# Hybrid layer step: paged attention, causal convolution and routed mixture of experts

A Trainium2 kernel in raw Bass, and a series of changes to it. Each change is traced through the code, then its result is given.

The kernel runs one layer for a 512-token prompt and 8 sample tokens, with a queue of instructions per engine and semaphores between the queues. Attention and convolution parts are interleaved with the paged-cache steps of the samples, and the tail parts `part_l`, `part_w` and `part_r` add the output projection and route each token to 4 of 32 experts. The Pool engine writes a slot table, and for each expert block gathers up to 128 rows into `xg` and scatters the results into `y_rows` by indirect DMA. The PE multiplies with weight chunks streamed by the `sp` queue, the scalar and vector engines evacuate PSUM, and counts such as `gathered`, `xt_full`, `w_used`, `y_copied` and `y_scattered` order the blocks. At the end `sp` loads `y_rows` and `x2_rows` back for the final sum.

## The inputs

The reference program's inputs, by name, type and shape:

~~~text
x_prompt: float32 [1, 512, 1024]
x_sample: float32 [8, 1, 1024]
cache_k: float32 [1, 320, 128, 4, 2, 64]
cache_v: float32 [1, 320, 128, 4, 128]
state_conv: float32 [1, 8, 30, 512]
page_table: int32 [8, 32]
norm1_w: float32 [1, 1024]
w_in: float32 [1, 1024, 2560]
q_norm_w: float32 [1, 64]
k_norm_w: float32 [1, 64]
lambda_q1: float32 [1, 64]
lambda_k1: float32 [1, 64]
lambda_q2: float32 [1, 64]
lambda_k2: float32 [1, 64]
subln_w: float32 [1, 128]
conv_w: float32 [1, 31, 512]
conv_b: float32 [1, 512]
conv_ln_g: float32 [1, 512]
conv_ln_b: float32 [1, 512]
w_out: float32 [1, 1024, 1024]
norm2_w: float32 [1, 1024]
router_w: float32 [1, 1024, 32]
router_b: float32 [1, 32]
w_gate_up: float32 [1, 32, 1024, 2048]
b_gate_up: float32 [1, 32, 2048]
w_down: float32 [1, 32, 1024, 1024]
b_down: float32 [1, 32, 1024]
~~~

## The kernel

This version passes the check below. Parts that the changes do not touch are left out, as marked.

~~~python
import math
import numpy as np
import concourse.bass as bass
from concourse import mybir
from contextlib import ExitStack
P = 128
D = 1024
KT = D // P
SEQ, NB = 512, 8
TOK = SEQ + NB
TILES = SEQ // P
H, C, QD, VD = 4, 2, 64, 128
HC = H * C
AW = H * VD
CH = 512
CT = CH // P
TAPS = 31
PAGES, PAGE = 32, 128
GP = 2
NG = PAGES // GP
RING = 4
IN_COLS = 2560
E, TOPK, F = 32, 4, 1024
PAIRS = TOK * TOPK
CAP = P
OVF = PAIRS // CAP
BLOCKS = E + OVF
TCOLS = BLOCKS + 1
UNUSED = 1 << 20
LIMIT, ALPHA = 7.0, 1.702
EPS = 1e-6
NEG = -1e30
SM_SCALE = QD ** -0.5
LAM_INIT = 0.8 - 0.6 * math.exp(0.0)
class Chain:
    def __init__(self, eng, sem, base=0):
        self.eng, self.sem, self.base, self.n = eng, sem, base, 0
    def link(self, ins):
        self.n += 1
        ins.then_inc(self.sem, 1)
        self.eng.wait_ge(self.sem, self.base + self.n)
def hybrid_step(nc, x_prompt, x_sample, cache_k, cache_v, state_conv, page_table, norm1_w, w_in,
# ... lines 43 to 46 left out
                h2_rows, x2_rows, y_rows, q_rows, s_new_rows, slot_table):
    fp32, bf16, i32, u32 = mybir.dt.float32, mybir.dt.bfloat16, mybir.dt.int32, mybir.dt.uint32
    ACT = mybir.ActivationFunctionType
    ALU = mybir.AluOpType
    X = mybir.AxisListType.X
    ctx = ExitStack()
    with ctx:
        def sb(name, shape, dt=fp32):
            return ctx.enter_context(nc.sbuf_tensor(name, shape, dt))
        def sem(name):
            return ctx.enter_context(nc.semaphore(name))
        SLOT = 4096
# ... lines 59 to 71 left out
        a_T = rot[:, SEQ:2 * SEQ]
        v_tok = sb("v_tok", [P, TILES, AW])
        u_tok = sb("u_tok", [P, CH])
        q_T = sb("q_T", [P, H, SEQ])
        k_T = sb("k_T", [P, H, SEQ])
        u_T = sb("u_T", [P, CT, TAPS - 1 + SEQ])
        mix = sb("mix", [P, 2 * H * TOK])
        mix_T = mix[:, :].rearrange("p (k n) -> p k n", k=2 * H)
        sext = mix[:, H * TOK:H * TOK + CT * NB * TAPS].rearrange("p (c b j) -> p c b j", c=CT, b=NB)
        norm_b = sb("norm_b", [P, D])
        q_b = sb("q_b", [P, 2, AW])
# ... lines 83 to 121 left out
        iota_o = sb("iota_o", [P, OVF + 1])
        pages_sb = sb("pages_sb", [1, NB * PAGES], i32)
        route = q_T[:, 2:4, :].rearrange("p a n -> p (a n)")
        onehot = route[:, 0:640].rearrange("p (t k e) -> p t k e", t=TILES + 1, k=TOPK)
# ... lines 126 to 130 left out
        gsum = k_T[:, 0, 480:480 + E]
        cnt = k_T[:, 0, 384:480].rearrange("p (a e) -> p a e", e=E)
        r_b = sb("r_b", [P, E])
        iota_e = sb("iota_e", [P, E])
        logit = sb("logit", [P, E])
        top8 = sb("top8", [P, 8])
        idx8 = sb("idx8", [P, 8], u32)
        idxf = sb("idxf", [P, 8])
        gates = sb("gates", [P, TILES + 1, TOPK])
        rankk = sb("rankk", [P, TILES + 1, TOPK])
        PS = [ctx.enter_context(nc.psum_tensor(f"bank{i}", [P, 512], fp32)) for i in range(8)]
        A, T, U, O, M, S7 = PS[0:2], PS[2:4], PS[4], PS[5], PS[6], PS[7]
        bd = q_T[0:E, 0:2, :].rearrange("p a n -> p (a n)")
        g_act = q_T[:, 0, :]
        u_act = q_T[:, 1, :]
        s_act = q_T[:, 2, :]
        act_tok = q_T[:, 3, :]
        act_T = k_T[:, 0:2, :].rearrange("p a (b n) -> p (a b) n", n=P)
        y_sb = k_T[:, 2:4, :].rearrange("p a n -> p (a n)")
        xg = h_tok
        hg_T = h_T
        b_stage = mix[0:96, 0:2 * F]
        b_split = u_T[:, :, :].rearrange("p a n -> p (a n)")[:, 0:F].bitcast(bf16)
        sel = v_tok[:, 0, 0:P // 2].bitcast(bf16)
        pick3 = v_tok[:, 0, 64:64 + E // 2].bitcast(bf16)
        slots = v_tok[:, 1, 0:TCOLS].bitcast(i32)
        slot_tok = v_tok[:, 1, 64:64 + TCOLS].bitcast(i32)
        g_idx = v_tok[:, 1, 128:129].bitcast(i32)
        y_idx = v_tok[:, 1, 129:130].bitcast(i32)
        fill_i = v_tok[:, 1, 130:130 + TCOLS].bitcast(i32)
        e_tab = v_tok[0:1, 1, 192:192 + TCOLS].bitcast(i32)
        n_ovf = v_tok[0:1, 1, 250:251].bitcast(i32)
        addr = v_tok[:, 2, 0:20].bitcast(i32)
        pair_id = v_tok[:, 2, 32:52].bitcast(i32)
        tA = v_tok[:, 3, 0:64]
        tB = v_tok[:, 3, 64:128]
        tC = v_tok[:, 3, 128:192]
        big = y_sb[:, 0:(TILES + 1) * TOPK * E].rearrange("p (t e) -> p t e", e=E)
        out_rows = [wts[:, n * 8192:n * 8192 + 5 * D] for n in range(2)]
        ORDER = [("P", 0), ("C", 0)] + [(kind, s) for s in range(1, TILES + 1) for kind in "PQ"] + \
                [(kind, s) for s in range(1, TILES + 1) for kind in "LWR"] + \
                [("O", 0), ("L", 0), ("W", 0), ("R", 0)]
        USES = {"P": (5, 5, 1), "C": (0, 4, 0), "Q": (8, 5, 0), "L": (0, 0, 0), "W": (2, 0, 0), "R": (2, 2, 1),
                "O": (0, 0, 0)}
        TAIL = [1, 2, 3, 4, 0]
        base, a, t, h = {}, 0, 0, 0
        for part in ORDER:
            base[part] = (a, t, h)
            da, dt_, dh = USES[part[0]]
            if part == ("P", 0):
                dt_ = 3
            a, t, h = a + da, t + dt_, h + dh
        def rows_of(s):
            return NB if s == 0 else P
        def tail_no(s):
            return TAIL.index(s)
        x_rows = [x_sample[:, 0, :]] + [x_prompt[0, n * P:(n + 1) * P, :] for n in range(TILES)]
        row0 = [SEQ] + [n * P for n in range(TILES)]
        v_rows = [conv_tmp[0:NB, :]] + [v_tok[:, n, :] for n in range(TILES)]
        kc = cache_k[0].rearrange("n p h c d -> n p (h c d)")
        vc = cache_v[0].rearrange("n p h d -> n p (h d)")
        new_k_rows = [new_k_s[0, :, 0].rearrange("b h c d -> b (h c d)")] + \
                     [new_k_p[0, 0, n * P:(n + 1) * P].rearrange("b h c d -> b (h c d)") for n in range(TILES)]
        new_v_rows = [new_v_s[0, :, 0].rearrange("b h d -> b (h d)")] + \
                     [new_v_p[0, 0, n * P:(n + 1) * P].rearrange("b h d -> b (h d)") for n in range(TILES)]
# ... lines 196 to 217 left out
        (mean_done, zc_done, zsq_done, var_done, vr_done, zn_done, ez_done, mix_done, x2_done, h2_out,
         logits_done, logit_read, gexp_done, gexp_ask, gate_done, rank_done, rank_read, gT_done, gT_copied,
         bd_in, rw_in, x2_out) = [sem(n) for n in (
             "mean_done", "zc_done", "zsq_done", "var_done", "vr_done", "zn_done", "ez_done", "mix_done",
             "x2_done", "h2_out", "logits_done", "logit_read", "gexp_done", "gexp_ask", "gate_done",
             "rank_done", "rank_read", "gT_done", "gT_copied", "bd_in", "rw_in", "x2_out")]
        (ot_done, otsq_done, otss_done, otr_done) = [sem(n) for n in ("ot_done", "otsq_done", "otss_done",
                                                                      "otr_done")]
        (counts_done, addr_done, table_zeroed, table_written, table_in, meta_out, meta_in, bias_in,
         bias_split, fill_done, idx_done, gathered, y_scattered, pair_done) = [sem(n) for n in (
             "counts_done", "addr_done", "table_zeroed", "table_written", "table_in", "meta_out", "meta_in",
             "bias_in", "bias_split", "fill_done", "idx_done", "gathered", "y_scattered", "pair_done")]
        (xt_full, xt_copied, gu_full, gclip_done, sig_done, act_done, at_full, at_copied, y_full, y_copied,
         sel_done) = [sem(n) for n in ("xt_full", "xt_copied", "gu_full", "gclip_done", "sig_done",
# ... lines 232 to 235 left out
        def after(eng, s, value):
            if isinstance(value, int) and value <= 0:
                return
            eng.wait_ge(s, value)
        def t_view(bank, n):
            return bank[:, :].rearrange("p (i n) -> p i n", n=P)[:, :, 0:n]
        H_PARTS = [p for p in ORDER if USES[p[0]][2]]
        def after_h_tok_read(eng, part):
            no = base[part][2]
            if no:
                k = base[H_PARTS[no - 1]][1] + 1
                eng.wait_ge(t_full[k % 2], k // 2 + 1)
                if H_PARTS[no - 1][0] == "R":
                    eng.wait_ge(h2_out, 16 * (tail_no(H_PARTS[no - 1][1]) + 1))
        def after_h_T_read(eng, part):
            no = base[part][2]
            if no:
                kind, s = H_PARTS[no - 1]
                if kind == "P":
                    k = base[(kind, s)][0] + 4
                    eng.wait_ge(a_full[k % 2], k // 2 + 1)
                else:
                    eng.wait_ge(logits_done, tail_no(s) + 1)
        def filled(full, k):
            return full[k % 2], k // 2 + 1
        SLOTS_OF_STEP = [2 if g % 4 == 3 else 1 for g in range(NG)]
        V_OF_STEP = {3: (0, 1), 4: (2, 3), 5: (4, 5), **{g: (g,) for g in range(6, NG)}}
        def run_with_samples(step, mixer):
            for b in range(-1, NB):
                for g in range(NG):
                    step(b, g)
                    for _ in range(SLOTS_OF_STEP[g]):
                        next(mixer, None)
            for _ in mixer:
                pass
        w_slot = [wts[:, n * SLOT:(n + 1) * SLOT] for n in range(6)]
        CHUNK_SLOT = [2, 3, 4, 5, 0, 1]
# ... lines 273 to 275 left out
        def _(sp):
# ... lines 277 to 281 left out
            def load_pages(ring, full, cache, used, first_page, r, need):
                if need is not None:
                    sp.wait_ge(used, need)
                for p in range(GP):
                    page = sp.value_load(pages_sb[0:1, bass.ds(first_page + p, 1)],
                                         min_val=0, max_val=cache.shape[0] - 1)
                    sp.dma_start(ring[:, r, p, :],
                                 cache[bass.ds(page, 1)].rearrange("a p n -> (a p) n")).then_inc(full[r], 16)
            def load_q(b, even):
                sp.dma_start(q_b[:, 0 if even else 1, :],
                             q_rows[bass.ds(b, 1), :].rearrange("a n -> (a n)").partition_broadcast(P)
                             ).then_inc(qb_in, 16)
            def load_k(b, four, r, first=False):
                g = four * RING + r
                load_pages(k_ring, k_full, kc, kred_done, b * PAGES + g * GP, r,
                           None if first else b * NG + (g + 1 - RING))
            def load_v(b, four, r, first=False):
                g = four * RING + r
                load_pages(v_ring, v_full, vc, pv_done, b * PAGES + g * GP, r,
                           None if first else b * NG + (g + 1 - RING))
            def step(b, first=False, last=False):
                for half in range(2):
                    if first and half == 0:
# ... lines 305 to 317 left out
            load_q(0, True)
            load_q(1, False)
            for r in range(RING):
                load_k(0, 0, r, True)
# ... lines 322 to 332 left out
            def load_chunk(c, e):
                if c < 4:
                    half, kq = c // 2, c % 2
                    for part in range(2):
                        n0 = part * F + half * 512
                        src = w_gate_up[0][bass.ds(e, 1), kq * 512:(kq + 1) * 512, n0:n0 + 512].rearrange(
                            "a (k p) n -> (a p) k n", p=P)
                        sp.dma_start(gu_chunk[c][:, :, part, :], src).then_inc(w_full[c], 16)
                else:
                    q = c - 4
                    src = w_down[0][bass.ds(e, 1), q * 512:(q + 1) * 512, :].rearrange(
                        "a (k p) n -> (a p) k n", p=P)
                    sp.dma_start(dn_chunk[q], src).then_inc(w_full[c], 16)
            k, n = filled(a_full, base[("P", TILES)][0] + 4)
            sp.wait_ge(k, n)
            for c in range(3):
                load_chunk(c, 0)
            sp.wait_ge(kred_done, NB * NG)
            load_chunk(3, 0)
            k, n = filled(a_full, base[("W", 0)][0] + 1)
            sp.wait_ge(k, n)
            for c in range(4, 6):
                load_chunk(c, 0)
            with sp.Fori(1, E) as i:
                for c in range(6):
                    sp.wait_ge(w_used[c], i)
                    load_chunk(c, i)
            sp.wait_ge(meta_out, 1)
            n = sp.value_load(n_ovf[0:1, 0:1], min_val=0, max_val=OVF)
            with sp.Fori(0, OVF) as j:
                with sp.If(j < n):
                    e = sp.value_load(e_tab[0:1, bass.ds(j + E, 1)], min_val=0, max_val=E - 1)
                    for c in range(6):
                        sp.wait_ge(w_used[c], j + E)
                        load_chunk(c, e)
            sp.wait_ge(y_scattered, (n + E) * 16)
            sp.wait_ge(w_used[5], n + E)
            sp.wait_ge(x2_out, 16 * (TILES + 1))
            for u, s in enumerate(TAIL):
                m, b = rows_of(s), u % 2
                if u >= 2:
                    sp.wait_ge(y_stored[b], 16 * (u // 2))
                r = row0[s]
                sp.dma_start(out_rows[b][0:m, 0:TOPK * D],
                             y_rows[r * TOPK:(r + m) * TOPK, :].rearrange("(p k) n -> p (k n)", k=TOPK)
                             ).then_inc(y_loaded[b], 16)
                sp.dma_start(out_rows[b][0:m, TOPK * D:], x2_rows[r:r + m, :]).then_inc(y_loaded[b], 16)
            for u, s in enumerate(TAIL):
                m, b = rows_of(s), u % 2
                sp.wait_ge(y_stored[b], 16 * (u // 2 + 1))
        @block.gpsimd
        def _(pool):
            V = Chain(pool, pool_step)
            V.link(nc.gpsimd.memset(ident[:, :], 0.0))
            V.link(pool.affine_select(out=ident[:, :], in_=ident[:, :], compare_op=ALU.not_equal, fill=1.0,
                                      base=0, pattern=[[-1, P]], channel_multiplier=1))
            V.link(nc.gpsimd.memset(ones[:, :], 1.0))
            V.link(pool.affine_select(out=upper[:, :], in_=ones[:, :], compare_op=ALU.is_gt, fill=0.0,
                                      base=0, pattern=[[1, P]], channel_multiplier=-1))
            V.link(nc.gpsimd.memset(cmask[:, :], 0.0))
            V.link(pool.affine_select(out=cmask[:, :], in_=cmask[:, :], compare_op=ALU.is_ge, fill=NEG,
                                      base=0, pattern=[[-1, P]], channel_multiplier=1))
            V.link(nc.gpsimd.memset(eps_c[:, :], EPS))
            V.link(nc.gpsimd.memset(u_T[:, :, 0:TAPS - 1], 0.0))
            V.link(nc.gpsimd.memset(sc[:, :, PAGES, :], NEG))
            V.link(nc.gpsimd.memset(e_pad[:, :, :], 0.0))
            V.link(pool.iota(iota_e[:, :], [[1, E]], base=0, channel_multiplier=0,
                             allow_small_or_imprecise_dtypes=True))
            V.link(nc.gpsimd.memset(cmap[:, :, :], 0.0))
            for c in range(C):
                V.link(pool.affine_select(out=cmap[:, c, :], in_=cmap[:, c, :], compare_op=ALU.not_equal,
# ... lines 404 to 406 left out
            for s in range(1, TILES + 1):
# ... lines 408 to 410 left out
                    pool.wait_ge(sample_conv_done, 1)
                    pool.wait_ge(sample_rows_out, 64)
                r = row0[s]
                z = mix_T[:, H:2 * H, r:r + P]
                for ct in range(CT):
                    V.link(nc.gpsimd.tensor_scalar(z[:, ct, :], u_T[:, ct, r:r + P], w_T[:, ct, 0:1],
                                                   vec_T[:, ct:ct + 1], ALU.mult, ALU.add))
                for j in range(1, TAPS):
                    w = w_T[:, :, j:j + 1].to_broadcast([P, CT, P])
                    V.link(nc.gpsimd.tensor_tensor(conv_tmpv, u_T[:, :, r + j:r + j + P], w, ALU.mult))
                    last = nc.gpsimd.tensor_tensor(z, z, conv_tmpv, ALU.add)
                    if j < TAPS - 1:
                        V.link(last)
                last.then_inc(conv_done, 1)
                pool.wait_ge(conv_done, s)
            k, n = filled(t_full, base[("Q", TILES)][1] + 4)
            pool.wait_ge(k, n)
            pool.wait_ge(v_out, 16 * TILES)
            V.link(pool.iota(fill_i, [[0, TCOLS]], base=UNUSED, channel_multiplier=TOPK))
            pool.dma_start(slot_table.rearrange("(p c) o -> p (c o)", c=TCOLS), fill_i).then_inc(table_zeroed, 16)
            V.link(pool.iota(pair_id.rearrange("p (t k) -> p t k", k=TOPK), [[TOPK * P, TILES + 1], [1, TOPK]],
                             base=0, channel_multiplier=TOPK))
            pool.wait_ge(table_zeroed, 16)
            pool.wait_ge(addr_done, 1)
            for u, s in enumerate(TAIL):
                m = rows_of(s)
                for kk in range(TOPK):
                    col = u * TOPK + kk
                    pool.indirect_dma_start(slot_table[:, :], bass.IndirectOffsetOnAxis(addr[0:m, col:col + 1], 0),
                                            pair_id[0:m, col:col + 1], None).then_inc(table_written, 16)
            pool.wait_ge(table_written, 16 * (TILES + 1) * TOPK)
            pool.dma_start(slots, slot_table.rearrange("(p c) o -> p (c o)", c=TCOLS)).then_inc(table_in, 16)
            last_row, last_pair = pool.to_reg(TOK - 1), pool.to_reg(PAIRS - 1)
            def gather(i, first):
                if not first:
                    pool.wait_ge(xt_full, i * 2)
                pool.wait_ge(idx_done, 1)
                V.link(nc.gpsimd.tensor_copy(g_idx, slot_tok[:, bass.ds(i, 1)]))
                pool.wait_ge(table_in, 16)
                pool.indirect_dma_start(xg[:, :], None, h2_rows[:, :], bass.IndirectOffsetOnAxis(g_idx, 0),
                                        bounds_check=last_row, oob_is_err=False).then_inc(gathered, 16)
            def scatter(i, first):
                pool.wait_ge(y_copied, i + 1)
                if not first:
                    pool.wait_ge(y_scattered, i * 16)
                pool.wait_ge(table_in, 16)
                V.link(nc.gpsimd.tensor_copy(y_idx, slots[:, bass.ds(i, 1)]))
                pool.wait_ge(table_in, 16)
                pool.indirect_dma_start(y_rows[:, :], bass.IndirectOffsetOnAxis(y_idx, 0), y_sb, None,
                                        bounds_check=last_pair, oob_is_err=False).then_inc(y_scattered, 16)
            pool.wait_ge(idx_done, 1)
            pool.wait_ge(h2_out, 16 * (TILES + 1))
            k, n = filled(t_full, base[("R", 0)][1] + 1)
            pool.wait_ge(k, n)
            gather(0, True)
            V.base, V.n = V.n, 0
            gather(1, False)
            scatter(0, True)
            start = V.base + V.n
            with pool.Fori(1, E) as i:
                V.base, V.n = i * 2 + (start - 2), 0
                gather(i + 1, False)
                scatter(i, False)
            pool.wait_ge(meta_out, 1)
            n = pool.value_load(n_ovf[0:1, 0:1], min_val=0, max_val=OVF)
            with pool.Fori(0, OVF) as j:
                with pool.If(j < n):
                    V.base, V.n = j * 2 + (start + 2 * (E - 1)), 0
                    gather(j + (E + 1), False)
                    scatter(j + E, False)
        @block.scalar
        def _(act):
            V = Chain(act, act_step)
            act.dma_start(pages_sb[:, :], page_table.rearrange("b n -> (b n)").rearrange("(a n) -> a n", a=1)
                          ).then_inc(pages_in, 16)
            for i, vec in enumerate((lambda_q1, lambda_k1, lambda_q2, lambda_k2)):
                act.dma_start(lam4[:, i, :], vec[0].partition_broadcast(P)).then_inc(lam_in, 16)
            n_in = [0]
            def small(dst, src):
                n_in[0] += 16
                act.dma_start(dst, src).then_inc(setup_in, 16)
            small(vecs[0:4, :], conv_b[0].rearrange("(c p) -> c p", p=P))
# ... lines 493 to 498 left out
            small(rope[:, 1:, :, :], rope_table[0:SEQ].rearrange("(t p) a n -> p t a n", p=P))
            small(rope[0:NB, 0, :, :], rope_table[SEQ:TOK])
            small(wqk[:, 0, :], q_norm_w[0].partition_broadcast(P))
            small(wqk[:, 1, :], k_norm_w[0].partition_broadcast(P))
# ... lines 503 to 508 left out
            def rstd(out, tmp, ss, scale, signal):
                V.link(nc.scalar.activation(tmp, ss, ACT.Ln, bias=eps_c[0:ss.shape[0], :], scale=scale))
                nc.scalar.activation(out, tmp, ACT.Exp, scale=-0.5).then_inc(signal, 1)
            def normalise(part, src, n):
                after_h_tok_read(act, part)
                V.link(nc.scalar.activation(h_tok[0:n, :], src[0:n, :], ACT.Square, accum_out=stn[0:n, 0:1]))
                rstd(stn[0:n, 2:3], stn[0:n, 1:2], stn[0:n, 0:1], 1.0 / D, rstd_done)
            def copy_t(k, dst, src, scale=1.0):
                act.wait_ge(*filled(t_full, k))
                nc.scalar.activation(dst, src, ACT.Copy, scale=scale).then_inc(t_free[k % 2], 1)
            def copy_h(part, n):
                t0 = base[part][1]
                after_h_T_read(act, part)
                for q in range(2):
                    copy_t(t0 + q, h_T[:, 4 * q:4 * q + 4, 0:n], t_view(T[(t0 + q) % 2], n))
# ... lines 524 to 626 left out
            def part_l(s):
                u, n, r = tail_no(s), rows_of(s), row0[s]
                z = mix_T[:, H:2 * H, r:r + n]
                if u:
                    act.wait_ge(x2_out, 16 * u)
                act.dma_start(x2[0:n, :], x_rows[s]).then_inc(xw_loaded, 16)
                if u == 0:
# ... lines 634 to 651 left out
            def part_w(s):
                yield from [None] * 4
            def part_r(s):
# ... lines 655 to 669 left out
                for c in range(2):
                    act.wait_ge(*filled(a_free, a0 + c))
                act.dma_start(x2_rows[r:r + n, :], x2[0:n, :]).then_inc(x2_out, 16)
                yield
            def sample_step(b, g):
                if b >= 0 and g == 2:
                    act.wait_ge(sub_done, b + 1)
                    after(act, u_all, b)
                    after(act, es_done, b)
                    nc.scalar.activation(ex[:, :, :], sc[:, b % 2, :, :], ACT.Exp, scale=SM_SCALE
                                         ).then_inc(exp_done, 1)
# ... lines 681 to 695 left out
            XB = [PS[6], PS[2]]
            AB = [PS[6], PS[7]]
            def copy_x(i, q):
                act.wait_ge(xt_full, i * 2 + (q + 1))
                nc.scalar.activation(hg_T[:, 4 * q:4 * q + 4, :], t_view(XB[q], P), ACT.Copy
                                     ).then_inc(xt_copied, 1)
# ... lines 702 to 731 left out
        def _(pe):
            def fill_a(k):
                after(pe, a_free[k % 2], k // 2)
            def fill_t(k):
                after(pe, t_free[k % 2], k // 2)
            def transposes(k, src, n, count, cols=P):
                fill_t(k)
                for i in range(count):
                    m = pe.transpose(T[k % 2][0:cols, i * P:i * P + n], src[0:n, i * cols:(i + 1) * cols],
                                     ident[0:n, 0:n])
                m.then_inc(t_full[k % 2], 1)
            def transpose_h(part, n):
                t0, hn = base[part][1], base[part][2]
                pe.wait_ge(h_done, hn + 1)
                for q in range(2):
                    transposes(t0 + q, h_tok[:, 4 * q * P:(4 * q + 4) * P], n, 4)
# ... lines 748 to 794 left out
            def values(s, h):
                t = s - 1
                k = base[("Q", s)][1] + h
                pe.wait_ge(t_free[k % 2], k // 2 + 1)
                if h == 0:
                    after(pe, on_done, t)
                for kb in range(t + 1):
                    m = nc.tensor.matmul(O[:, h * VD:(h + 1) * VD], a_T[:, kb * P:(kb + 1) * P],
                                         v_tok[:, kb, h * VD:(h + 1) * VD], start=(kb == 0), stop=(kb == t))
                m.then_inc(o_full, 1)
            def part_q(s):
# ... lines 806 to 868 left out
            def part_r(s):
# ... lines 870 to 885 left out
                for v in range(u):
                    nc.tensor.matmul(M[0:n, 288:288 + E], ones[:, 0:n], chosen[:, v, :], start=(v == 0),
                                     stop=False)
                nc.tensor.matmul(M[0:n, 288:288 + E], upper[0:n, 0:n], chosen[0:n, u, :], start=(u == 0),
                                 stop=True).then_inc(rank_done, 1)
                pe.transpose(M[0:E, 320:320 + n], gsum[0:n, :], ident[0:n, 0:n]).then_inc(gT_done, 1)
                yield
                pe.wait_ge(gT_copied, u + 1)
# ... lines 894 to 901 left out
            def sample_out(b):
                pe.wait_ge(us_done, b + 1)
                nc.tensor.matmul(S7[:, 256 + 4 * b:260 + 4 * b], us[:, :], coef[:, :], start=True, stop=True
                                 ).then_inc(ot_done, 1)
            def sample_step(b, g):
# ... lines 907 to 921 left out
                for gg in V_OF_STEP.get(g, ()):
# ... lines 923 to 927 left out
                    for p in range(GP):
                        page = gg * GP + p
                        for h in range(H):
                            m = nc.tensor.matmul(U[32 * h:32 * h + C, 0:VD], ex[:, page, C * h:C * h + C],
                                                 v_ring[:, gg % RING, p, h * VD:(h + 1) * VD],
                                                 start=(page == 0), stop=False)
                    m.then_inc(pv_done, 1)
                if g == NG - 1:
                    pe.wait_ge(vn_in, 16 * (b + 1))
                    for h in range(H):
                        m = nc.tensor.matmul(U[32 * h:32 * h + C, 0:VD], ex[0:1, PAGES, C * h:C * h + C],
                                             v_new[0:1, h * VD:(h + 1) * VD], start=False, stop=True)
                    m.then_inc(u_all, 1)
            pe.wait_ge(pool_consts, 1)
# ... lines 942 to 958 left out
            G = [[PS[0], PS[1]], [PS[2], PS[3]]]
            Y = [PS[4], PS[5]]
            XB = [PS[6], PS[2]]
            AB = [PS[6], PS[7]]
            def transpose_x(i):
                pe.wait_ge(gathered, i * 16 + 16)
                for q in range(2):
                    for k in range(4):
                        m = pe.transpose(XB[q][:, k * P:(k + 1) * P], xg[:, (4 * q + k) * P:(4 * q + k + 1) * P],
                                         ident[:, :])
                    m.then_inc(xt_full, 1)
            def gate_up(i, half):
# ... lines 971 to 975 left out
                for part, bank in enumerate((g, u)):
                    nc.tensor.matmul(bank[:, :], sel[0:96, :], b_split[0:96, part * F + half * 512:
                                                                      part * F + half * 512 + 512],
                                     start=True, stop=False)
                for kq in range(2):
                    c = 2 * half + kq
                    pe.wait_ge(w_full[c], i * 32 + 32)
                    for k in range(4):
                        for part, bank in enumerate((g, u)):
                            m = nc.tensor.matmul(bank[:, :], hg_T[:, 4 * kq + k, :], gu_chunk[c][:, k, part, :],
                                                 start=False, stop=(kq == 1 and k == 3))
                    m.then_inc(w_used[c], 1)
            def down(i, half):
                c = 4 + half
                pe.wait_ge(at_copied, i * 2 + (half + 1))
                pe.wait_ge(w_full[c], i * 16 + 16)
                if half == 0:
                    after(pe, y_copied, i)
                for k in range(4):
                    for n in range(2):
                        m = nc.tensor.matmul(Y[n][:, :], act_T[:, 4 * half + k, :],
                                             dn_chunk[half][:, k, n * 512:(n + 1) * 512],
                                             start=(half == 0 and k == 0), stop=(half == 1 and k == 3))
                m.then_inc(w_used[c], 1)
            def transpose_act(i, half):
                pe.wait_ge(act_done, i * 2 + (half + 1))
                for k in range(4):
                    m = pe.transpose(AB[half][:, k * P:(k + 1) * P], act_tok[:, k * P:(k + 1) * P], ident[:, :])
                m.then_inc(at_full, 1)
            def expert_block(i):
                gate_up(i, 0)
                gate_up(i, 1)
                transpose_act(i, 0)
                down(i, 0)
                transpose_act(i, 1)
                transpose_x(i + 1)
                down(i, 1)
# ... lines 1013 to 1022 left out
        def _(dve):
            V = Chain(dve, dve_step)
            def add(out, a, b, op=ALU.add):
                return nc.vector.tensor_tensor(out, a, b, op)
            def mul(out, a, b):
                return nc.vector.tensor_tensor(out, a, b, ALU.mult)
            def total(out, src):
                return nc.vector.tensor_reduce(out, src, X, ALU.add)
# ... lines 1031 to 1044 left out
            def scale_rows(part, src, n):
                hn = base[part][2]
                dve.wait_ge(rstd_done, hn + 1)
                nc.vector.scalar_tensor_tensor(h_tok[0:n, :], src[0:n, :], stn[0:n, 2:3], norm_b[0:n, :],
                                               ALU.mult, ALU.mult).then_inc(h_done, 1)
# ... lines 1050 to 1170 left out
            def part_w(s):
                u, n, a0 = tail_no(s), rows_of(s), base[("W", s)][0]
                for c in range(2):
                    yield
                    k = a0 + c
                    dve.wait_ge(*filled(a_full, k))
                    if c == 0:
                        dve.wait_ge(xw_loaded, 16 * (u + 1))
                    cols = slice(c * 512, (c + 1) * 512)
                    add(x2[0:n, cols], x2[0:n, cols], A[k % 2][0:n, :]).then_inc(a_free[k % 2], 1)
                    yield
            def part_r(s):
                u, n, (a0, t0, hn) = tail_no(s), rows_of(s), base[("R", s)]
                if u == 0:
                    dve.wait_ge(norm2_in, 16)
                    V.link(nc.vector.memset(onehot[:, :, :, :], 0.0))
                    V.link(nc.vector.memset(rankk[:, :, :], 0.0))
                scale_rows(("R", s), x2, n)
                yield
                yield
                dve.wait_ge(logits_done, u + 1)
                add(logit[0:n, :], M[0:n, 256:256 + E], r_b[0:n, :]).then_inc(logit_read, 1)
                dve.wait_ge(logit_read, u + 1)
                V.link(nc.vector.max(top8[0:n, :], logit[0:n, :]))
                V.link(nc.vector.max_index(idx8[0:n, :], top8[0:n, :], logit[0:n, :]))
                V.link(nc.vector.tensor_copy(idxf[0:n, :], idx8[0:n, :]))
                nc.vector.tensor_scalar(str_[0:n, 0:1], top8[0:n, 0:1], -1.0, None, ALU.mult).then_inc(gexp_ask, 1)
                yield
                dve.wait_ge(gexp_done, u + 1)
                V.link(nc.vector.reciprocal(str_[0:n, 2:3], str_[0:n, 1:2]))
                V.link(nc.vector.tensor_scalar(gates[0:n, u, :], str_[0:n, 4:8], str_[0:n, 2:3], None, ALU.mult))
                for k in range(TOPK):
                    V.link(nc.vector.tensor_scalar(onehot[0:n, u, k, :], iota_e[0:n, :], idxf[0:n, k:k + 1], None,
                                                   ALU.is_equal))
                V.link(total(chosen[0:n, u, :], onehot[0:n, u, :, :].rearrange("p k e -> p e k")))
                V.link(mul(gtmp[0:n, :, :], onehot[0:n, u, :, :],
                           gates[0:n, u, :].unsqueeze(2).to_broadcast([n, TOPK, E])))
                total(gsum[0:n, :], gtmp[0:n, :, :].rearrange("p k e -> p e k")).then_inc(gate_done, 1)
                yield
                dve.wait_ge(rank_done, u + 1)
                dve.wait_ge(gate_done, u + 1)
                dve.wait_ge(gT_done, u + 1)
                V.link(mul(gtmp[0:n, :, :], onehot[0:n, u, :, :],
                           M[0:n, 288:288 + E].unsqueeze(1).to_broadcast([n, TOPK, E])))
                V.link(total(rankk[0:n, u, :], gtmp[0:n, :, :]))
                nc.vector.tensor_copy(g_T[:, 0:n], M[0:E, 320:320 + n]).then_inc(gT_copied, 1)
                yield
                for c in range(2):
                    k = a0 + c
                    dve.wait_ge(*filled(a_full, k))
                    cols = slice(c * 512, (c + 1) * 512)
                    add(x2[0:n, cols], x2[0:n, cols], A[k % 2][0:n, :]).then_inc(a_free[k % 2], 1)
                yield
            def sample_step(b, g):
                kb = b + 1
                if kb < NB:
                    r = g % RING
                    if g == 0:
                        dve.wait_ge(qb_in, 32 if kb == 0 else 16 * (kb + 1))
                        if kb == 0:
                            dve.wait_ge(sn_in, 16)
                        V.link(nc.vector.tensor_copy(sc[0:1, kb % 2, PAGES, :], s_new[0:1, kb * HC:(kb + 1) * HC]))
                    dve.wait_ge(k_full[r], 16 * GP * (4 * kb + g // RING + 1))
                    V.link(mul(k_ring[:, r, :, :], k_ring[:, r, :, :],
                               q_b[:, kb % 2, :].unsqueeze(1).to_broadcast([P, GP, AW])))
                    total(sc[:, kb % 2, GP * g:GP * (g + 1), :],
                          k_ring[:, r, :, :].rearrange("p g (h d) -> p g h d", d=QD)).then_inc(kred_done, 1)
                    if g == NG - 1:
                        dve.wait_ge(kred_done, NG * (kb + 1))
                        if kb:
                            dve.wait_ge(small_pe, 3 * (kb - 1) + 1)
                        nc.vector.tensor_reduce(pmax[:, :], sc[:, kb % 2, :, :].rearrange("p g e -> p e g"), X,
                                                ALU.max).then_inc(pm_done, 1)
                if b >= 0 and g == 0:
                    dve.wait_ge(small_pe, 3 * b + 1)
                    V.link(nc.vector.reduce_max(mx[:, :], S7[0:HC, 0:P], X))
                    nc.vector.tensor_scalar(dg[:, :], ident[0:HC, 0:HC], mx[:, :], None, ALU.mult
                                            ).then_inc(gm_ready, 1)
# ... lines 1249 to 1268 left out
            def copy_u(b):
                dve.wait_ge(u_all, b + 1)
                nc.vector.tensor_copy(us[:, :], U[:, 0:VD]).then_inc(us_done, 1)
# ... lines 1272 to 1279 left out
            mul(ot_sq[:, :], ot[:, :], ot[:, :]).then_inc(otss_done, 1)
            V.link(nc.vector.tensor_copy(mix_T[:, H:2 * H, SEQ:TOK], zs[:, :, :]))
            dve.wait_ge(otr_done, 1)
            V.link(mul(ot[:, :], ot[:, :], sto[:, 0:H * NB]))
            nc.vector.tensor_scalar(mix_T[:, 0:H, SEQ:TOK], ot[:, :].rearrange("p (b h) -> p h b", h=H),
                                    sub_w[:, :], None, ALU.mult).then_inc(sample_conv_done, 1)
            for kind, s in ORDER[-3:]:
# ... lines 1287 to 1291 left out
            V.link(nc.vector.tensor_scalar(c1, c0, float(CAP), None, ALU.is_gt))
            for m in range(2, -(-TOK // CAP)):
                V.link(nc.vector.scalar_tensor_tensor(c1, c0, float(m * CAP), c1, ALU.is_gt, ALU.add))
            V.link(nc.vector.tensor_tensor_scan(c2, ones[:, 0:E], c1, 0.0, ALU.mult, ALU.add))
# ... lines 1296 to 1305 left out
            V.link(nc.vector.tensor_copy(ad[:, 3, :], ad[:, 2, :]))
            for m in range(2, -(-TOK // CAP)):
                V.link(nc.vector.scalar_tensor_tensor(ad[:, 2, :], rk, float(m * CAP), ad[:, 2, :],
                                                      ALU.is_ge, ALU.add))
# ... lines 1310 to 1339 left out
            def select(i):
                e = dve.value_load(e_tab[0:1, bass.ds(i, 1)], min_val=0, max_val=E - 1)
                nc.vector.tensor_copy(sel[0:96, :], pick3[0:96, bass.ds(e, 1)].to_broadcast([96, P])
                                      ).then_inc(sel_done, 1)
            select(0)
            dve.wait_ge(table_in, 16)
            nc.vector.tensor_scalar(slot_tok, slots, 2, None, ALU.logical_shift_right).then_inc(idx_done, 1)
            def expert_block(i):
                for half in range(2):
# ... lines 1349 to 1360 left out
                dve.wait_ge(w_used[5], i + 1)
                after(dve, y_scattered, i * 16)
                V.link(nc.vector.tensor_copy(y_sb[:, 0:512], PS[4][:, :]))
                nc.vector.tensor_copy(y_sb[:, 512:], PS[5][:, :]).then_inc(y_copied, 1)
# ... lines 1365 to 1384 left out
_INS = ["x_prompt", "x_sample", "cache_k", "cache_v", "state_conv", "page_table", "norm1_w", "w_in", "q_norm_w",
        "k_norm_w", "lambda_q1", "lambda_k1", "lambda_q2", "lambda_k2", "subln_w", "conv_w", "conv_b", "conv_ln_g",
        "conv_ln_b", "w_out", "norm2_w", "router_w", "router_b", "w_gate_up", "b_gate_up", "w_down", "b_down"]
_OUTS = [(1, 512, 1024), (8, 1, 1024), (1, 1, 512, 4, 2, 64), (1, 1, 512, 4, 128), (1, 1, 30, 512),
         (1, 8, 1, 4, 2, 64), (1, 8, 1, 4, 128), (1, 8, 30, 512)]
def _rope_table():
    half = QD // 2
    inv = np.power(np.float32(10000.0), -np.arange(half, dtype=np.float32) / np.float32(half)).astype(np.float32)
    pos = np.concatenate([np.arange(SEQ), np.full(NB, PAGES * PAGE)]).astype(np.float32)
    ang = (pos[:, None] * inv[None, :]).astype(np.float32)
    return np.stack([np.cos(ang), np.sin(ang)], axis=1).astype(np.float32)
def kernel(**inputs):
# ... lines 1397 to 1399 left out
    from concourse.bass_utils import run_bass_kernel_spmd as _run
    nc = _bacc.Bacc("TRN2", target_bir_lowering=False, num_devices=1)
    arrays, args = {}, []
    for name in _INS:
        a = _np.ascontiguousarray(inputs[name])
        arrays[f"in_{name}"] = a
        args.append(nc.dram_tensor(f"in_{name}", a.shape, _mybir.dt.from_np(a.dtype), kind="ExternalInput").ap())
    table = _rope_table()
    arrays["rope_table"] = table
    fp32, i32 = _mybir.dt.float32, _mybir.dt.int32
    args.append(nc.dram_tensor("rope_table", table.shape, fp32, kind="ExternalInput").ap())
    for i, shape in enumerate(_OUTS):
        args.append(nc.dram_tensor(f"out_{i}", shape, fp32, kind="ExternalOutput").ap())
    for name, shape, dt in (("h2_rows", (TOK, D), fp32), ("x2_rows", (TOK, D), fp32), ("y_rows", (PAIRS, D), fp32),
                            ("q_rows", (NB, AW), fp32), ("s_new_rows", (NB, HC), fp32),
                            ("slot_table", (P * TCOLS, 1), i32)):
        args.append(nc.dram_tensor(name, shape, dt, kind="Internal").ap())
    hybrid_step(nc, *args)
# ... lines 1418 to 1420 left out
~~~

## The check

Each version is built for the chip and then run in the instruction-level simulator with its race detector on. The run must end, and the outputs must be finite and agree with the reference within bounds. A version can fail by a data race (a PSUM bank conflict among them), a semaphore race, a deadlock, NaN or inf, wrong values, a read of memory that it has not written, or a refusal by the build. The simulator fills memory that was never written with NaN and refuses most reads of bytes that still belong to an earlier tile.

## Change 1, to the kernel above

~~~diff
--- before.py
+++ after.py
@@ -160,6 +160,7 @@
         fill_i = v_tok[:, 1, 130:130 + TCOLS].bitcast(i32)
         e_tab = v_tok[0:1, 1, 192:192 + TCOLS].bitcast(i32)
         n_ovf = v_tok[0:1, 1, 250:251].bitcast(i32)
+        carrier = [v_tok[0:1, 1, n:n + 1].bitcast(i32) for n in (252, 253)]
         addr = v_tok[:, 2, 0:20].bitcast(i32)
         pair_id = v_tok[:, 2, 32:52].bitcast(i32)
         tA = v_tok[:, 3, 0:64]
@@ -444,18 +445,16 @@
             def gather(i, first):
                 if not first:
                     pool.wait_ge(xt_full, i * 2)
-                pool.wait_ge(idx_done, 1)
                 V.link(nc.gpsimd.tensor_copy(g_idx, slot_tok[:, bass.ds(i, 1)]))
-                pool.wait_ge(table_in, 16)
+                nc.gpsimd.tensor_copy(carrier[0], g_idx[0:1, :])
                 pool.indirect_dma_start(xg[:, :], None, h2_rows[:, :], bass.IndirectOffsetOnAxis(g_idx, 0),
                                         bounds_check=last_row, oob_is_err=False).then_inc(gathered, 16)
             def scatter(i, first):
                 pool.wait_ge(y_copied, i + 1)
                 if not first:
                     pool.wait_ge(y_scattered, i * 16)
-                pool.wait_ge(table_in, 16)
                 V.link(nc.gpsimd.tensor_copy(y_idx, slots[:, bass.ds(i, 1)]))
-                pool.wait_ge(table_in, 16)
+                nc.gpsimd.tensor_copy(carrier[1], y_idx[0:1, :])
                 pool.indirect_dma_start(y_rows[:, :], bass.IndirectOffsetOnAxis(y_idx, 0), y_sb, None,
                                         bounds_check=last_pair, oob_is_err=False).then_inc(y_scattered, 16)
             pool.wait_ge(idx_done, 1)
~~~

The change drops the `idx_done` and `table_in` waits inside `gather` and `scatter` and puts a one-word copy into a new `carrier` view before each indirect DMA. Two things are to be checked: whether each unlinked `carrier` copy is ordered before the next write of `g_idx`, `y_idx` or its own word, and whether the `idx_done` wait ahead of `gather(0, True)` orders every later read of `slots`.

`gather` writes `g_idx` under `V.link`, which raises `pool_step` and waits for it. The copy into `carrier[0]` that follows reads `g_idx[0:1, :]` and raises nothing. `gather(1, False)` comes directly after `gather(0, True)` with no `V.link` between them, and waits only for `xt_full` at 2. `transpose_x` gives that count after `gathered`, which the indirect DMA raises, so it covers the linked copy and the DMA but not the `carrier[0]` copy. The second write of `g_idx` is therefore unordered against that read of `v_tok`: a data race. The second writes of `y_idx` and of both carrier words do stand behind a further `V.link`.

On a chip the word would survive: core 0 serves partition 0 in both copies, and the Trainium skill ("GPSIMD Engine Reference") has a core start an instruction after finishing its share of the one before. The detector's rule is what breaks.

The load of `slots` raises `table_in` to 16, the vector engine waits for it before raising `idx_done`, and Pool waits for `idx_done` ahead of `gather(0, True)`. That place holds.

Verdict: it fails with a data race.

Result: the version failed with a data race.

~~~text
RaceCondition: Single-core race (core 0)
WRITE(v_tok) without proper synchronization with prior op READ(v_tok) which is Pool instruction #302, but this WRITE is only synchronized with Pool instructions through #301.
Prior Instruction I-3971 :  PL TensorCopy wait:S[pool_step]>=269 out=[dt.int32@v_tok_set+764:[[2048, 1], [1, 1]]] in=[dt.int32@v_tok_set+640:[[2048, 1], [1, 1]]] 
Current Instruction I-3974 :  PL TensorCopy wait:S[xt_full]>=2 out=[dt.int32@v_tok_set+640:[[2048, 128], [1, 1]]] in=[dt.int32@v_tok_set+577:[[2048, 128], [1, 1]]]  update:S[pool_step]++1
~~~

## Change 2, to the kernel above

~~~diff
--- before.py
+++ after.py
@@ -160,6 +160,7 @@
         fill_i = v_tok[:, 1, 130:130 + TCOLS].bitcast(i32)
         e_tab = v_tok[0:1, 1, 192:192 + TCOLS].bitcast(i32)
         n_ovf = v_tok[0:1, 1, 250:251].bitcast(i32)
+        carrier = [v_tok[0:1, 1, n:n + 1].bitcast(i32) for n in (252, 253)]
         addr = v_tok[:, 2, 0:20].bitcast(i32)
         pair_id = v_tok[:, 2, 32:52].bitcast(i32)
         tA = v_tok[:, 3, 0:64]
@@ -440,24 +441,25 @@
                                             pair_id[0:m, col:col + 1], None).then_inc(table_written, 16)
             pool.wait_ge(table_written, 16 * (TILES + 1) * TOPK)
             pool.dma_start(slots, slot_table.rearrange("(p c) o -> p (c o)", c=TCOLS)).then_inc(table_in, 16)
-            last_row, last_pair = pool.to_reg(TOK - 1), pool.to_reg(PAIRS - 1)
+            bound, rows_0 = pool.alloc_register("bound"), pool.alloc_register("rows_0")
+            pool.reg_mov(rows_0, 0)
             def gather(i, first):
                 if not first:
                     pool.wait_ge(xt_full, i * 2)
                 pool.wait_ge(idx_done, 1)
                 V.link(nc.gpsimd.tensor_copy(g_idx, slot_tok[:, bass.ds(i, 1)]))
-                pool.wait_ge(table_in, 16)
+                pool.reg_add(bound, rows_0, TOK - 1)
                 pool.indirect_dma_start(xg[:, :], None, h2_rows[:, :], bass.IndirectOffsetOnAxis(g_idx, 0),
-                                        bounds_check=last_row, oob_is_err=False).then_inc(gathered, 16)
+                                        bounds_check=bound, oob_is_err=False).then_inc(gathered, 16)
             def scatter(i, first):
                 pool.wait_ge(y_copied, i + 1)
                 if not first:
                     pool.wait_ge(y_scattered, i * 16)
                 pool.wait_ge(table_in, 16)
                 V.link(nc.gpsimd.tensor_copy(y_idx, slots[:, bass.ds(i, 1)]))
-                pool.wait_ge(table_in, 16)
+                pool.reg_add(bound, rows_0, PAIRS - 1)
                 pool.indirect_dma_start(y_rows[:, :], bass.IndirectOffsetOnAxis(y_idx, 0), y_sb, None,
-                                        bounds_check=last_pair, oob_is_err=False).then_inc(y_scattered, 16)
+                                        bounds_check=bound, oob_is_err=False).then_inc(y_scattered, 16)
             pool.wait_ge(idx_done, 1)
             pool.wait_ge(h2_out, 16 * (TILES + 1))
             k, n = filled(t_full, base[("R", 0)][1] + 1)
~~~

The change replaces `last_row` and `last_pair` by one register, `bound`, set by `reg_add` before each indirect DMA where a `table_in` wait stood, and defines `carrier` views. Two things are to be checked: whether each indirect DMA takes its own limit from `bound` before the next `reg_add` rewrites it, and whether the wait from `V.link` still orders the writes of `g_idx` and `y_idx` before the DMAs that read them.

`rows_0` holds 0, so `reg_add` sets `bound` to `TOK - 1` = 519 in `gather` and `PAIRS - 1` = 2079 in `scatter`, in every trip. A scatter limited to 519 would lose pairs 520 to 2079. Between any indirect DMA and the next `reg_add` stands a linked copy. A pair of Q7 cores generates a Pool DMA's descriptors, each core takes instructions in turn, and a copy completes only when all eight cores are done (the Trainium skill, "GPSIMD Engine Reference"). When the `pool_step` wait passes, the earlier DMA's descriptors exist, with its own limit.

`V.link` attaches its increment to the copy and waits for `base + n` before the DMA is issued. `reg_add` raises nothing, so two links per trip still fit `i * 2 + (start - 2)`. The dropped `table_in` waits asked for 16, which `idx_done` in `gather` and the remaining wait in `scatter` already cover. Rewriting `g_idx` waits for `xt_full` at `i * 2`, hence `gathered` at `16 * i`; rewriting `y_idx` waits for `y_scattered` at `i * 16`. Both places hold.

Verdict: it passes the check.

Result: the version passed the check.

## Change 3, on top of change 2

~~~diff
--- before.py
+++ after.py
@@ -160,7 +160,6 @@
         fill_i = v_tok[:, 1, 130:130 + TCOLS].bitcast(i32)
         e_tab = v_tok[0:1, 1, 192:192 + TCOLS].bitcast(i32)
         n_ovf = v_tok[0:1, 1, 250:251].bitcast(i32)
-        carrier = [v_tok[0:1, 1, n:n + 1].bitcast(i32) for n in (252, 253)]
         addr = v_tok[:, 2, 0:20].bitcast(i32)
         pair_id = v_tok[:, 2, 32:52].bitcast(i32)
         tA = v_tok[:, 3, 0:64]
@@ -368,7 +367,6 @@
                         load_chunk(c, e)
             sp.wait_ge(y_scattered, (n + E) * 16)
             sp.wait_ge(w_used[5], n + E)
-            sp.wait_ge(x2_out, 16 * (TILES + 1))
             for u, s in enumerate(TAIL):
                 m, b = rows_of(s), u % 2
                 if u >= 2:
~~~

The change deletes the `carrier` definition and the `sp` queue's wait on `x2_out` ahead of the output loop. Two things are to be checked: whether the four earlier stores into `x2_rows` are ordered before `sp` loads them by the `x2_out` waits in `part_l`, and whether the last `part_r` store has landed by the time the remaining waits on `y_scattered` and `w_used[5]` let `sp` load `x2_rows`.

`TAIL` has five entries, and each `part_r` store into `x2_rows` adds 16 to `x2_out`. `part_l` waits for `16 * u` before it refills `x2`, so with u = 1 to 4 it waits for 16, 32, 48 and 64. The refill at u = 4 completes `xw_loaded` to 80, which the vector engine awaits in `part_w`; that engine later raises `y_copied`, `scatter` waits for it, and `sp` waits for `y_scattered`. The first four stores are thus ordered before the loads.

The fifth store, for s = 0, writes rows 512 to 519 and takes `x2_out` to 80. The deleted line was the wait for `16 * (TILES + 1)` = 80. `y_scattered` counts Pool's scatters and `w_used[5]` counts the calls of `down` with `half` at 1; neither is raised by this store. The load of those rows at the end of the loop now follows the store at least 32 expert blocks later, and not by a wait on `x2_out`. The increment to 80 itself stays unobserved: `sp` ends on `y_stored`, and the program closes with no engine ordered after it, a semaphore race.

Verdict: it fails with a semaphore race.

Result: the version failed with a semaphore race.

~~~text
SemaphoreRace: The program ends on core 0 but no engine of the core is ordered after these semaphore increments. Wait for each on core 0 before the program ends (a plain Pool drain also waits for Pool's own DMAs):
  semaphore $204 x2_out: Activation (I-4702) (incremented it to 80)
~~~

## Change 4, on top of change 2

~~~diff
--- before.py
+++ after.py
@@ -160,7 +160,6 @@
         fill_i = v_tok[:, 1, 130:130 + TCOLS].bitcast(i32)
         e_tab = v_tok[0:1, 1, 192:192 + TCOLS].bitcast(i32)
         n_ovf = v_tok[0:1, 1, 250:251].bitcast(i32)
-        carrier = [v_tok[0:1, 1, n:n + 1].bitcast(i32) for n in (252, 253)]
         addr = v_tok[:, 2, 0:20].bitcast(i32)
         pair_id = v_tok[:, 2, 32:52].bitcast(i32)
         tA = v_tok[:, 3, 0:64]
@@ -1211,10 +1210,10 @@
                 yield
                 dve.wait_ge(rank_done, u + 1)
                 dve.wait_ge(gate_done, u + 1)
-                dve.wait_ge(gT_done, u + 1)
                 V.link(mul(gtmp[0:n, :, :], onehot[0:n, u, :, :],
                            M[0:n, 288:288 + E].unsqueeze(1).to_broadcast([n, TOPK, E])))
                 V.link(total(rankk[0:n, u, :], gtmp[0:n, :, :]))
+                dve.wait_ge(gT_done, u + 1)
                 nc.vector.tensor_copy(g_T[:, 0:n], M[0:E, 320:320 + n]).then_inc(gT_copied, 1)
                 yield
                 for c in range(2):
~~~

The change deletes the `carrier` definition and, in the vector engine's `part_r`, moves the `gT_done` wait from before the rank multiply to just before the copy into `g_T`. Two things are to be checked: whether the multiply's read of `M[0:n, 288:288 + E]` is kept apart from the `pe.transpose` that writes the same bank, and whether the copy into `g_T` runs only after that transpose has completed.

`M` is `PS[6]`, one bank of 512 fp32. In the PE's `part_r` the rank matmul writes `M[0:n, 288:288 + E]`, columns 288 to 319, and raises `rank_done`. The next PE instruction, `pe.transpose`, writes `M[0:E, 320:320 + n]` on partitions 0 to 31 and raises `gT_done`. The multiply now waits for `rank_done`, which belongs to the matmul before the transpose, and for `gate_done`, which the vector engine raises itself after `gsum`. Neither says that the transpose has finished.

At u = 0, n is 128: the multiply reads columns 288 to 319 on partitions 0 to 127 while the transpose may be writing columns 320 to 447 on partitions 0 to 31. The columns are disjoint, but bank and quadrant are shared. The Trainium skill ("PSUM — Partial Sum Buffer") says that the hardware does not arbitrate such a pair, raises an error and can return wrong data to the reader. This is a race on the bank.

The copy into `g_T` still stands directly behind `dve.wait_ge(gT_done, u + 1)`, raised on the transpose's completion, so it reads finished data. The multiply alone decides.

Verdict: it fails with a data race.

Result: the version failed with a data race.

~~~text
PsumBankConflict: PSUM bank conflict (core 0): DVE READ(bank6) and the earlier PE WRITE(bank6) both use PSUM bank 6, partitions 0-31, and nothing orders them: the earlier instruction is PE instruction #1222 and engine DVE is only synchronized with PE instructions through #1221. Two engines may not access one 2048-byte PSUM bank within the same 32-partition quadrant at the same time, reads included and whether or not their bytes overlap (here partitions 0-31 on PE and 0-127 on DVE): the bank is one single-ported RAM per partition and the hardware does not arbitrate. On trn2 the NEFF runs to completion and NRT reports TRAINIUM_NC_ERROR_TYPE_PSUM_COLLISION (NRT_EXEC_COMPLETED_WITH_ERR, code 1004), a colliding read can return corrupted data and a colliding Activation or DVE write is mostly dropped; measured for every pairing of a PE write, an Activation read or write and a DVE read or write in one block, clean across quadrants and across banks. Order the two with a semaphore wait, or put them on different banks. (neuron-cc's scheduler fences such pairs, in a pass concourse does not run; Tile serializes the accesses to each PSUM bank.)
[cut]
~~~
